# A change to a kernel

A Trainium2 kernel in Tile. Each change is traced through the code before it is run; then its result is given, and at the end why.

## The inputs

From the reference program:

~~~python
D_MODEL = 1024
BATCH = 1
SEQ = 2048
DEPTH = 1
PLE_DIM = 256
D_MIX = D_MODEL
W_GRP = D_MIX // 4
N_HEADS_GRP = 4
HEAD_DIM = W_GRP // N_HEADS_GRP
GMLP_CHUNK = 128
RGLRU_CONV = 4
RGLRU_C = 8.0
HGRN_CHUNK = 64
POOL_WINDOWS = (2, 4, 8, 16)
D_FF = 2816
FFN_CONV = 3
EPS = 1e-6
COLS_A = 2 * W_GRP
COLS_B = 2 * W_GRP
COLS_C = 4 * W_GRP
COLS_D = W_GRP
OFF_B = COLS_A
OFF_C = OFF_B + COLS_B
OFF_D = OFF_C + COLS_C
D_PROJ = OFF_D + COLS_D
kernel_name = "hymba_style_gmlp_rglru_hgrn2_pool_hybrid"
~~~

The reference program's inputs, by name, type and shape:

~~~text
x: float32 [1, 2048, 1024]
p: float32 [1, 1, 2048, 256]
norm1_g: float32 [1, 1024]
w_in: float32 [1, 1024, 2304]
a_ln_g: float32 [1, 256]
a_ln_b: float32 [1, 256]
a_ws: float32 [1, 4, 128, 128]
a_bs: float32 [1, 4, 128]
b_conv_w: float32 [1, 4, 256]
b_conv_b: float32 [1, 256]
b_wa: float32 [1, 4, 64, 64]
b_ba: float32 [1, 256]
b_wx: float32 [1, 4, 64, 64]
b_bx: float32 [1, 256]
b_lam: float32 [1, 256]
c_lb: float32 [1, 256]
c_norm_g: float32 [1, 64]
d_w: float32 [1, 4, 64, 64]
d_scale: float32 [1, 256]
w_out: float32 [1, 1024, 1024]
norm2_g: float32 [1, 1024]
w_up: float32 [1, 1024, 5632]
ffn_conv_w: float32 [1, 3, 5632]
ffn_conv_b: float32 [1, 5632]
w_down: float32 [1, 2816, 1024]
norm3_g: float32 [1, 1024]
w_pe: float32 [1, 256, 1024]
w_pg: float32 [1, 1024, 1024]
final_g: float32 [1024]
~~~

## The kernel

This version passes the check below. Parts that the changes do not touch are left out, as marked.

~~~python
import itertools
from contextlib import ExitStack
from types import SimpleNamespace
import numpy as np
import concourse.bass as bass
import concourse.tile as tile
from concourse import mybir
from concourse.masks import make_identity
from concourse._compat import with_exitstack
F32 = mybir.dt.float32
F32R = mybir.dt.float32r
BF16 = mybir.dt.bfloat16
# ... lines 13 to 16 left out
P = 128
D = 1024
KD = 8
C = 512
NT = 4
FF = 2816
NJ = FF // P
EPS = 1e-6
ZCOL = dict(f0=1280, f1=1408, q0=1024, q1=1152, xb0=512, xb1=640, d0=2048, d1=2176,
            gb0=768, gb1=896, g0=1792, g1=1920, u0=0, u1=128)
ZB = list(ZCOL)
W_Z = {n: i for i, n in enumerate(ZB)}
W_IV = 14
W_OUT = W_IV + 4
W_UP = W_OUT + 8
W_DN = W_UP + 2 * NJ
W_PG = W_DN + NJ
W_PE = W_PG + 8
W_ALL = W_PE + 2
CN = {}
_n = 0
for _name, _w in (("g1", 8), ("g2", 8), ("g3", 8), ("cw", 8), ("cb", 2), ("ba", 2), ("bx", 2), ("lam", 2),
                  ("clb", 2), ("cng", 1), ("ds", 2), ("lg", 2), ("lb", 2), ("fg", 8), ("fw", 132), ("fb", 44)):
# ... lines 40 to 59 stand in the diff
    mhalf = cst.tile([P, 16], F32, tag="mhalf", name="mhalf")
    G.memset(mhalf, -0.5)
    ones = cst.tile([P, P], F32, tag="ones", name="ones")
    V.memset(ones, 1.0)
    onesr = cst.tile([P, P], F32R, tag="onesr", name="onesr")
    V.tensor_copy(onesr, ones)
    def cc(name, i=0, n=1):
        return col[:, CN[name] + i:CN[name] + i + n]
    ctx.enter_context(tc.manual_schedule(engines={nc.tensor.engine}))
    order = []
    for c in range(NCH):
        order += [W_Z[n] for n in ("f0", "f1", "q0", "q1")] + [W_IV + i for i in range(4)]
        order += [W_Z[n] for n in ("xb0", "xb1", "d0")]
# ... lines 73 to 126 stand in the diff
    def w_take(expect):
        wpos[2] += 1
        i, hi, lo = wq.pop(0)
# ... lines 130 to 136 stand in the diff
        S.activation(hi, src, AF.Copy)
        lo = mk(name + "l")
        (eng or G).tensor_tensor(lo, src, hi.bitcast(F32), op=ALU.subtract)
        return hi, lo
    def block_k(ps, w, hT, k, terms=((1, 0), (0, 1), (0, 0))):
        ks = slice(k * P, (k + 1) * P)
        for i, (a, b) in enumerate(terms):
            T.matmul(ps, w[a][:, ks], hT[k][b], start=(k == 0 and i == 0), stop=(k == KD - 1 and i == 2))
    def block(wi, hT):
        wh, wl = w_next(wi)
        ps = pm.tile([P, C], F32, tag="mm", name="mm")
        for k in range(KD):
            block_k(ps, (wh, wl), hT, k)
        return ps
    def moving(acc, wi, act, first, last, tokens=False, ts=slice(0, C)):
        wh, wl = w_next(wi)
        for i in range(4):
            for k in range(2):
                ah, al = (a[:, ts] for a in act[k])
                f, l = first and k == 0, last and k == 1
                sl = slice(i * P, (i + 1) * P)
                if tokens:
                    wsl = slice(k * C, (k + 1) * C)
                    T.matmul(acc[i], al[:, sl], wh[:, wsl], start=f, stop=False)
                    T.matmul(acc[i], ah[:, sl], wl[:, wsl], start=False, stop=False)
                    T.matmul(acc[i], ah[:, sl], wh[:, wsl], start=False, stop=l)
                else:
                    wsl = slice(k * C + i * P, k * C + (i + 1) * P)
                    T.matmul(acc[i][:, ts], wl[:, wsl], ah, start=f, stop=False)
                    T.matmul(acc[i][:, ts], wh[:, wsl], al, start=False, stop=False)
                    T.matmul(acc[i][:, ts], wh[:, wsl], ah, start=False, stop=l)
    def acc4(n=NT):
# ... lines 169 to 177 stand in the diff
            G.tensor_tensor(sq, xb, xb, op=ALU.mult)
        else:
            S.activation(sq, xb, AF.Square)
        if N.n:
            V.tensor_tensor(N.sum, N.sum, sq, op=ALU.add)
        N.n += 1
    def n_split(N, eng=None):
        N.hls = split(N.sum, "ns", eng, N.hl)
    def n_ss(N, whole=False, eng=None):
        nt = N.sums[0].shape[1] // P
        ps = px.tile([P, C], F32, tag="mx", name="mx")
        ms = sm.tile([P, nt], F32, tag="ms", name="ms")
        if N.hls:
            for i, t in enumerate(N.hls):
                T.matmul(ps, onesr, t, start=(i == 0), stop=(i == 1))
            dg = N.tmp().rearrange("p (a b) -> p a b", a=nt)
            V.tensor_tensor(dg, ps.rearrange("p (a b) -> p a b", a=nt),
                            ident.unsqueeze(1).broadcast_to([P, nt, P]), op=ALU.mult)
            V.tensor_reduce(ms, dg, axis=mybir.AxisListType.X, op=ALU.add)
            V.tensor_scalar(ms, ms, 1.0 / D, EPS, op0=ALU.mult, op1=ALU.add)
        else:
            for i in range(nt):
                for t in N.sums:
# ... lines 201 to 208 stand in the diff
            e.tensor_tensor(d, ident.unsqueeze(1).broadcast_to(sh), t.unsqueeze(2).broadcast_to(sh), op=ALU.mult)
            return d.rearrange("p a b -> p (a b)")
# ... lines 211 to 219 stand in the diff
        n = N.d[0][1].shape[1]
        ps = px.tile([P, C], F32, tag="mx", name="mx")[:, :n]
        for i, (o, d) in enumerate(N.d):
            T.matmul(ps, o, d, start=(i == 0), stop=(i == len(N.d) - 1))
        N.rb = ps
        if not psum:
            N.rb = N.rbt()[:, :n]
            S.activation(N.rb, ps, AF.Copy)
    def n_gain(N, xb, gname, k):
        a = N.tmp()
        V.scalar_tensor_tensor(a, xb, cc(gname, k), N.rb, op0=ALU.mult, op1=ALU.mult)
        return a
    def n_out(N, xb, gname, k, hkt=None, eng=None):
        return split(n_gain(N, xb, gname, k), "hT", eng, hkt)
    def gained(ps, g, name):
        hi = hkt(name + "h")
        S.activation(hi, ps, AF.Identity, scale=g)
        lo = hkt(name + "l")
        V.scalar_tensor_tensor(lo, ps, g, hi.bitcast(F32), op0=ALU.mult, op1=ALU.subtract)
# ... lines 239 to 246 stand in the diff
                t = xp.tile([P, 2, C], F32, tag="x", name="x")
                nc.sync.dma_start(t, src[c, :, 2 * i:2 * i + 2])
                xs += [t[:, 0], t[:, 1]]
            return xs
        xs0 = []
        for k in range(KD):
            if k % 2 == 0:
                t = xp.tile([P, 2, C], F32, tag="x", name="x")
            xs0.append(t[:, k % 2])
# ... lines 256 to 280 left out
        mf = xp.tile([P, 7, 64], F32, tag="xo", name="mf", bufs=4)
# ... lines 282 to 286 left out
        def half(name, shape=None, dt=F32):
            return m1.tile(shape or [P, C], dt, tag="half", name=name, bufs=3)
        def hs(h):
            return slice(h * 64, (h + 1) * 64)
        def n_new1(tag="qk"):
            sr = mt("s4", "nl", [P, 2, 16 + C])
            ta = mt("s2", "na", [P, 2, 16 + C])
            tb = mt(tag, "nb")
            tmp = itertools.cycle([ta[:, 0, :C], ta[:, 1, :C], tb[:, 0], tb[:, 1]])
            dg = iter([mt(f"kg{i}", "nd", [P, C], dt=F32R) for i in range(2)])
            hl = iter(())
            if tag == "qk":
                t = mt("xc", "ns", dt=F32R)
                hl = iter([t[:, 0], t[:, 1]])
            return n_new(lambda: sr[:, 0, :C], lambda: sr[:, 1, :C], lambda: next(tmp), lambda dt: next(dg),
                         lambda name: next(hl))
        def c_f(st, fb, ps=None):
# ... lines 304 to 312 left out
        def c_q(st, fb, ps=None):
# ... lines 314 to 320 left out
            for i in range(2):
                sl = slice(i * 256, (i + 1) * 256)
# ... lines 323 to 325 left out
            for i in range(2):
                sl = slice(i * 256, (i + 1) * 256)
# ... lines 328 to 378 left out
        def c_diag(st):
            st.al = sm.tile([P, 16], F32, tag="al", name="al")
# ... lines 381 to 389 left out
                ps = pa.tile([P, 2, 2, P], F32, tag="acc", name="acc")
# ... lines 391 to 394 left out
        def c_kv(st):
            st.s = []
            for i in range(2):
                pkv = pa.tile([P, 2, 2, P], F32, tag="acc", name="acc")
# ... lines 399 to 402 left out
                for n in range(2):
                    cur = sidx[0]
# ... lines 405 to 415 left out
                pso = pa.tile([P, 2, 2, P], F32, tag="acc", name="acc")
# ... lines 417 to 457 left out
        def c_out(st):
            for fb in range(2):
                pst = px.tile([P, C], F32, tag="mx", name="mx")
                for n in range(NT):
                    T.transpose(pst[:, n * P:(n + 1) * P], st.o[n // 2][:, n % 2, fb * P:(fb + 1) * P], ident)
                gs = st.gs[:, fb]
                V.scalar_tensor_tensor(gs, pst, hng, gs, op0=ALU.mult, op1=ALU.mult)
                st.mix[4 + fb] = split(gs, "mx", V)
# ... lines 466 to 531 left out
            return xp.tile([P, C], F32R, tag="xo", name=name, bufs=4)
# ... lines 533 to 556 left out
        def b_gates(st):
            t2 = mt("t2")
            ti = mt("ti")
# ... lines 560 to 565 left out
                ps = pa.tile([P, C], F32, tag="acc", name="acc")
# ... lines 567 to 569 left out
        def b_scan(st):
            t2, ti, xc = st.t2, st.ti, st.xc
# ... lines 572 to 596 left out
        def d_in(st, fb):
# ... lines 598 to 607 left out
            W = 16 + C
            s2 = mt("s2", shape=[P, 2, W])
            s4 = mt("s4", shape=[P, 2, W])
            st.pl = s2[:, :, 16:]
            lo, up = hs(0), hs(1)
# ... lines 613 to 616 left out
            first = half("first", [P, 2, 16]) if st.c == 0 else None
# ... lines 618 to 629 left out
                ps = pa.tile([P, C], F32, tag="acc", name="acc")
                bdmm(ps, 4 + fb, st.ps[fb])
                st.mix[6 + fb] = gained(ps, cc("ds", fb), "mx")
        with tc.manual_schedule(engines={nc.vector.engine, nc.scalar.engine}):
# ... lines 634 to 647 left out
            psf = [pa.tile([P, C], F32, tag="acc", name="acc") for _ in range(2)]
# ... lines 649 to 671 left out
            psq = [pm.tile([P, C], F32, tag="mm", name="mm")]
# ... lines 673 to 682 left out
            h1 = [split(a, "hT", V) for a in a01]
# ... lines 684 to 689 left out
            h1 += [n_out(N, xs0[k], "g1", k, eng=V) for k in (2, 3)]
            h1 += [n_out(N, xs0[k], "g1", k) for k in (4, 5)]
            c_q(st, 0, zs[2])
            scaled(3, psq[1])
            h1 += [n_out(N, xs0[k], "g1", k) for k in (6, 7)]
            c_q(st, 1, zs[3])
            V.tensor_copy(msk, mf)
            for h in range(4):
                G.affine_select(out=ws[:, h, :], in_=ws[:, h, :], pattern=[[1, P]], compare_op=ALU.is_ge, fill=0.0,
                                base=0, channel_multiplier=-1)
        bds = [c1.tile([P, 6 * P], F32R, tag=t, name=t) for t in ("bdh", "bdl")]
        S.activation(bds[0], bdr, AF.Copy)
# ... lines 702 to 712 stand in the diff
            blocks = [lambda kp=kp: iv(st, kp) for kp in range(4)]
            blocks += [lambda: b_conv(st, 0), lambda: b_conv(st, 1), lambda: d_in(st, 0)]
            for i, blk in enumerate(blocks):
                blk()
                if c or i > 1:
                    next(rest)()
# ... lines 719 to 737 left out
            a_sv(st, 0)
            b_scan(st)
            c_g(st, 0)
            a_sv(st, 1)
# ... lines 742 to 974 stand in the diff
                if ti and i == 3:
                    sums.append(t)
                else:
                    V.tensor_tensor(sums[0], sums[0], t, op=ALU.add)
            for i in range(4):
                for k in range(KD):
                    sl = slice(i * P, (i + 1) * P)
# ... lines 982 to 1001 stand in the diff
    x = A(x)[0]
    SEQ = x.shape[0]
    w_in, w_out, w_up, w_down, w_pe, w_pg = (A(t)[0] for t in (w_in, w_out, w_up, w_down, w_pe, w_pg))
    def blk(w, c0):
        return w.reshape(KD, P, -1)[:, :, c0:c0 + P].transpose(1, 0, 2).reshape(P, D)
    def mov(w, kp, c0):
        return w.reshape(-1, P, w.shape[1])[2 * kp:2 * kp + 2, :, c0:c0 + C].transpose(1, 0, 2).reshape(P, D)
    iv = np.concatenate([w_in[:, 1536:1792], w_in[:, 256:512]], axis=1)
    t = [blk(w_in, ZCOL[n]) for n in ZB]
    t += [mov(iv, kp, 0) for kp in range(4)]
    t += [mov(w_out, kp, hf * C) for hf in range(2) for kp in range(4)]
    t += [blk(w_up, j * P + e * FF) for j in range(NJ) for e in range(2)]
    t += [mov(w_down, kp, hf * C) for hf in range(2) for kp in range(NJ // 2)]
    t += [mov(w_pg, kp, hf * C) for hf in range(2) for kp in range(4)]
    t += [mov(w_pe, 0, hf * C) for hf in range(2)]
    wpk = np.stack(t)
# ... lines 1018 to 1038 left out
    for g, w in enumerate((2, 4, 8, 16)):
        invd[64 * (g % 2):64 * (g % 2) + 64, g // 2] = 1.0 / np.minimum(np.arange(1, 17), w).astype(np.float32)
    pT = A(p)[0, 0].reshape(SEQ, 2, P).transpose(2, 1, 0)
    xT = x.T.reshape(KD, P, SEQ // C, C).transpose(2, 1, 0, 3)
    r = dict(x=xT, pT=pT, wpk=wpk, cols=cols, bd=bd, wsT=wsT, bsr=bsr,
             masks=masks, invd=invd)
    return {k: np.ascontiguousarray(v) for k, v in r.items()}
_INS = ["x", "pT", "wpk", "cols", "bd", "wsT", "bsr", "masks", "invd"]
def kernel(**inputs):
# ... lines 1048 to 1054 stand in the diff
        arrays[f"in_{name}_dram"] = a
        args.append(nc.dram_tensor(f"in_{name}_dram", a.shape, mybir.dt.from_np(a.dtype), kind="ExternalInput").ap())
    shape = lay["x"].shape
    o = nc.dram_tensor("out_0_dram", shape, F32, kind="ExternalOutput").ap()
# ... lines 1059 to 1061 left out
    res = np.asarray(r.results[0]["out_0_dram"]).reshape(shape)
    return np.ascontiguousarray(res.transpose(0, 3, 2, 1)).reshape(1, shape[0] * C, D)
~~~

## The check

Each version is built for the chip and then run in the instruction-level simulator with its race detector on. The run must end, and the outputs must be finite and agree with the reference within bounds. A version can fail by a data race, a semaphore race, a deadlock, NaN or inf, wrong values, a read of memory that it has not written, or a refusal by the build. The simulator fills memory that was never written with NaN and refuses most reads of bytes that still belong to an earlier tile. Tile gives a tile its slot at its first write; tiles of one tag take their slots in the order in which the code first writes them, while other ready work may be reordered; a deadlock over slots is found when the kernel is built.

## Change 1, to the kernel above

~~~diff
--- before.py
+++ after.py
@@ -40,20 +40,20 @@
     CN[_name] = _n
     _n += _w
 NCOL = _n
-FFG = (4, 6, 6, 6)
 @with_exitstack
 def trunk(ctx: ExitStack, tc: tile.TileContext, x, pT, wpk, cols, bd, wsT, bsr, masks, invd, out):
     nc = tc.nc
     V, S, G, T = nc.vector, nc.scalar, nc.gpsimd, nc.tensor
     NCH = x.shape[0]
     cst = ctx.enter_context(tc.tile_pool(name="cst", bufs=1))
-    hk = ctx.enter_context(tc.tile_pool(name="hk", bufs=28))
     wp = ctx.enter_context(tc.tile_pool(name="wp", bufs=2))
     sm = ctx.enter_context(tc.tile_pool(name="sm", bufs=2))
     pm = ctx.enter_context(tc.tile_pool(name="pm", bufs=2, space=PSUM))
     pa = ctx.enter_context(tc.tile_pool(name="pa", bufs=4, space=PSUM))
     px = ctx.enter_context(tc.tile_pool(name="px", bufs=2, space=PSUM))
     x1d = tc.dram_tile([NCH, P, KD, C], F32, name="x1d")
+    actd = tc.dram_tile([NCH // 2, NJ, P, 2, C], F32, name="actd")
+    ppd = tc.dram_tile([NCH, KD, P, C], F32, name="ppd")
     col = cst.tile([P, NCOL], F32, tag="col", name="col")
     ident = cst.tile([P, P], F32, tag="ident", name="ident")
     make_identity(nc, ident)
@@ -73,54 +73,82 @@
         order += [W_Z[n] for n in (("d1", "gb0") if c else ("gb0", "d1"))]
         order += [W_Z[n] for n in ("gb1", "g0", "g1", "u0", "u1")]
         order += [W_OUT + hf * 4 + kp for hf in range(2) for kp in (3, 1, 2, 0)]
-    for c in range(NCH):
-        j0 = 0
-        for gi, g in enumerate(FFG):
-            ups = [W_UP + 2 * (j0 + j) + e for j in range(g) for e in range(2)]
-            dns = []
-            if gi:
-                gp = FFG[gi - 1]
-                dns = [W_DN + hf * (NJ // 2) + (j0 - gp) // 2 + kp for hf in range(2) for kp in range(gp // 2)]
-                order += ups[:2] + dns + ups[2:]
-            elif c:
-                order += ups[:4] + [W_PG + i for i in range(4)] + [W_PE] + [W_PG + 4 + i for i in range(4)] + [W_PE + 1] + ups[4:]
-            else:
-                order += ups
-            j0 += g
-        g = FFG[-1]
-        order += [W_DN + hf * (NJ // 2) + (j0 - g) // 2 + kp for hf in range(2) for kp in range(g // 2)]
-    order += [W_PE, W_PE + 1] + [W_PG + i for i in range(4)]
-    wq, wr = [], []
+    for pr in range(NCH // 2):
+        order += [W_PE, W_PE + 1] * 2 + [("u", j) for j in range(NJ)]
+        for th in range(2):
+            order += [W_DN + hf * (NJ // 2) + kp for hf in range(2) for kp in range(NJ // 2)]
+        for th in range(2):
+            order += [W_PG + hf * 4 + kp for hf in range(2) for kp in range(4)]
+    order = order[:-4]
+    wq, wr, hks = [], [], []
     wpos = [0, 0, 0]
+    def w_raw(i, parts=1):
+        raw = wp.tile([P, D], F32, tag="wr", name="wr", bufs=3)
+        w = D // parts
+        for n in range(parts):
+            nc.sync.dma_start(raw[:, n * w:(n + 1) * w], wpk[i, :, n * w:(n + 1) * w])
+        return raw
     def w_load(parts=1):
-        raw = wp.tile([P, D], F32, tag="wr", name="wr", bufs=2)
-        w = D // parts
-        for i in range(parts):
-            nc.sync.dma_start(raw[:, i * w:(i + 1) * w], wpk[order[wpos[0]], :, i * w:(i + 1) * w])
+        e = order[wpos[0]]
+        if isinstance(e, tuple):
+            wr.append([w_raw(W_UP + 2 * e[1] + i) for i in range(2)])
+        else:
+            wr.append(w_raw(e, parts))
         wpos[0] += 1
-        wr.append(raw)
-    def w_split(eng=None, parts=1):
-        raw = wr.pop(0)
-        n = wpos[1]
-        eng = eng or (V if (order[n] >= W_IV or n < 16) and n != 5 else G)
-        hi = wp.tile([P, D], F32R, tag="wh", name="wh", bufs=3)
-        lo = wp.tile([P, D], F32R, tag="wl", name="wl", bufs=3)
+    def w_tile(dt=F32R, name="wh"):
+        return wp.tile([P, D], dt, tag=name, name=name, bufs=4)
+    def w_hl(raw, parts=1, eng=None):
+        hi, lo = w_tile(name="wh"), w_tile(name="wl")
         w = D // parts
         for i in range(parts):
             S.activation(hi[:, i * w:(i + 1) * w], raw[:, i * w:(i + 1) * w], AF.Copy)
         for i in range(parts):
             sl = slice(i * w, (i + 1) * w)
-            eng.tensor_tensor(lo[:, sl], raw[:, sl], hi[:, sl].bitcast(F32), op=ALU.subtract)
-        wq.append((order[wpos[1]], hi, lo))
+            (eng or V).tensor_tensor(lo[:, sl], raw[:, sl], hi[:, sl].bitcast(F32), op=ALU.subtract)
+        return hi, lo
+    def w_up(g, v):
+        H = D // 2
+        a11, a12, a21, a22 = g[:, :H], g[:, H:], v[:, :H], v[:, H:]
+        x1 = w_hl(g)
+        sa = hks[1].tile([P, D], F32, tag="sw", name="sa", bufs=1)
+        s2, s1 = sa[:, :H], sa[:, H:]
+        V.tensor_tensor(s1, a21, a22, op=ALU.add)
+        V.tensor_tensor(s2, s1, a11, op=ALU.subtract)
+        x2 = w_hl(sa)
+        V.tensor_tensor(s2, a12, s2, op=ALU.subtract)
+        V.tensor_tensor(s1, a11, a21, op=ALU.subtract)
+        hl = [hks[1].tile([P, H], F32R, tag=t, name=t, bufs=1) for t in ("w5h", "w5l")]
+        S.activation(hl[0], a22, AF.Copy)
+        V.tensor_tensor(hl[1], a22, hl[0].bitcast(F32), op=ALU.subtract)
+        x3 = w_hl(sa)
+        def part(x, i):
+            return tuple(t[:, i * H:(i + 1) * H] for t in x)
+        return dict(A11=part(x1, 0), A12=part(x1, 1), S2=part(x2, 0), S1=part(x2, 1), S4=part(x3, 0),
+                    S3=part(x3, 1), A22=tuple(hl))
+    def w_split(eng=None, parts=1):
+        raw = wr.pop(0)
+        n = wpos[1]
+        if isinstance(order[n], tuple):
+            wq.append((order[n], w_up(*raw), None))
+        else:
+            eng = eng or (V if (order[n] >= W_IV or n < 16) and n != 5 else G)
+            wq.append((order[n],) + w_hl(raw, parts, eng))
         wpos[1] += 1
     def w_load_to(n):
         while wpos[0] < len(order) and wpos[0] < n:
             w_load()
     def w_ahead(eng=None):
-        while wpos[1] < len(order) and wpos[1] < wpos[2] + 3:
+        def ready():
+            n = wpos[1]
+            if n == len(order):
+                return False
+            u = isinstance(order[n], tuple)
+            return n < wpos[2] + (2 if u else 3) and (not u or len(hks) > 1)
+        while ready():
             w_load_to(wpos[1] + 1)
             w_split(eng)
-        w_load_to(wpos[1] + 2)
+        n = wpos[1]
+        w_load_to(n + (1 if n < len(order) and isinstance(order[n], tuple) else 2))
     def w_next(expect):
         w_ahead()
         return w_take(expect)
@@ -130,7 +158,7 @@
         assert i == expect, (i, expect)
         return hi, lo
     def hkt(name):
-        return hk.tile([P, C], F32R, tag="hk", name=name)
+        return hks[0].tile([P, C], F32R, tag="hk", name=name)
     def split(src, name, eng=None, mk=None):
         mk = mk or hkt
         hi = mk(name + "h")
@@ -169,9 +197,13 @@
         return [pa.tile([P, C], F32, tag="acc", name="acc") for _ in range(n)]
     def acc2():
         return [pm.tile([P, C], F32, tag="mm", name="mm") for _ in range(2)]
+    banks = itertools.cycle((0, 0, 0, 0, 1, 1, 0, 0, 0, 0, 1, 1))
+    def acc6():
+        return [(pm.tile([P, C], F32, tag="mm", name="mm") if next(banks) else
+                 pa.tile([P, C], F32, tag="acc", name="acc")) for _ in range(4)]
     def n_new(nsum, rb, tmp, diag, hl=None):
         t = nsum()
-        return SimpleNamespace(sum=t, sums=[t], hl=hl, hls=None, rbt=rb, tmp=tmp, diag=diag, n=0)
+        return SimpleNamespace(sum=t, sums=[t], hl=hl, hls=None, rbt=rb, tmp=tmp, diag=diag, n=0, rtag="rs", late=False)
     def n_sq(N, xb, pool=False):
         sq = N.tmp() if N.n else N.sum
         if pool:
@@ -201,8 +233,13 @@
                     T.matmul(ps[:, i:i + 1], t[:, i * P:(i + 1) * P], ones[:, 0:1], start=(t is N.sums[0]),
                              stop=(t is N.sums[-1]))
             V.tensor_scalar(ms, ps[:, :nt], 1.0 / D, EPS, op0=ALU.mult, op1=ALU.add)
-        r = sm.tile([P, nt], F32, tag="rs", name="rs")
-        G.tensor_tensor(r, ms, mhalf[:, :nt], op=ALU.pow)
+        N.r = sm.tile([P, nt], F32, tag=N.rtag, name="rs", bufs=NCH if N.rtag == "rx" else 2)
+        G.tensor_tensor(N.r, ms, mhalf[:, :nt], op=ALU.pow)
+        if not N.late:
+            n_diag(N, whole, eng)
+    def n_diag(N, whole=False, eng=None, tag="r"):
+        r = N.r
+        nt = r.shape[1]
         sh = [P, nt, P]
         def diag(t, e, dt):
             d = N.diag(dt)[:, :nt * P].rearrange("p (a b) -> p a b", a=nt)
@@ -211,9 +248,9 @@
         if whole:
             N.d = [(ones, diag(r, V, F32))]
             return
-        rh = sm.tile([P, nt], F32R, tag="rh", name="rh")
+        rh = sm.tile([P, nt], F32R, tag=tag + "h", name="rh")
         V.tensor_copy(rh, r)
-        rl = sm.tile([P, nt], F32, tag="rl", name="rl")
+        rl = sm.tile([P, nt], F32, tag=tag + "l", name="rl")
         V.tensor_tensor(rl, r, rh.bitcast(F32), op=ALU.subtract)
         N.d = [(onesr, diag(rh.bitcast(F32), V, F32R)), (onesr, diag(rl, eng or G, F32R))]
     def n_rb(N, psum=False):
@@ -239,8 +276,10 @@
         return hi, lo
     with ExitStack() as st:
         c1 = st.enter_context(tc.tile_pool(name="c1", bufs=1))
+        hk = st.enter_context(tc.tile_pool(name="hk", bufs=28))
         xp = st.enter_context(tc.tile_pool(name="xp", bufs=4))
         m1 = st.enter_context(tc.tile_pool(name="m1", bufs=1))
+        hks.append(hk)
         def load1(src, c):
             xs = []
             for i in range(4):
@@ -702,11 +741,13 @@
         G.tensor_tensor(bds[1], bdr, bds[0].bitcast(F32), op=ALU.subtract)
         carry = SimpleNamespace(hb=halo_b, hprev=hprev, hd=halo_d)
         sidx = [0]
+        NX = []
         for c in range(NCH):
             if c:
                 st = SimpleNamespace(c=c, h1=h1, mix=[None] * 8, gg=[])
                 for fb in range(2):
                     c_f(st, fb)
+                n_ss(NX[c - 1])
                 for fb in range(2):
                     c_q(st, fb)
             rest = iter([lambda i=i: c_level(st, i) for i in range(7)])
@@ -742,233 +783,303 @@
             c_o(st)
             b_out(st)
             c_g(st, 1)
-            xs = load1(x, c + 1) if c + 1 < NCH else load1(x1d, 0)
-            N = n_new1()
-            for k in range(KD):
-                n_sq(N, xs[k])
-            n_split(N)
+            more = c + 1 < NCH
+            if more:
+                xs = load1(x, c + 1)
+                N = n_new1()
+                for k in range(KD):
+                    n_sq(N, xs[k])
+                n_split(N)
             a_u(st, 0)
             a_u(st, 1)
             c_norm(st)
             h1 = []
-            gn = "g1" if c + 1 < NCH else "g2"
-            steps = [lambda: c_out(st), lambda: n_ss(N), lambda: n_rb(N)]
-            steps += [lambda ks=ks: h1.extend([n_out(N, xs[k], gn, k) for k in ks])
-                      for ks in ((0, 1), (2, 3), (4, 5), (6,), (7,))]
+            steps = [lambda: c_out(st)]
+            if more:
+                steps += [lambda: n_ss(N), lambda: n_rb(N)]
+                steps += [lambda ks=ks: h1.extend([n_out(N, xs[k], "g1", k) for k in ks])
+                          for ks in ((0, 1), (2, 3), (4, 5), (6,), (7,))]
+            NX.append(n_new(lambda: sm.tile([P, C], F32, tag="xsum", name="xsum", bufs=1), None, lambda: half("xsq"), None))
+            NX[c].rtag, NX[c].late = "rx", True
             for hf in range(2):
                 acc = acc4() if hf == 0 else acc2() + acc4(2)
                 for i, kp in enumerate((3, 1, 2, 0)):
                     moving(acc, W_OUT + hf * 4 + kp, st.mix[2 * kp:2 * kp + 2], kp == 3, kp == 0)
-                    steps.pop(0)()
+                    if steps:
+                        steps.pop(0)()
                 for i in range(4):
                     k = hf * 4 + i
                     xo = xp.tile([P, C], F32, tag="xo", name="xo", bufs=4)
                     nc.sync.dma_start(xo, x[c, :, k])
                     V.tensor_tensor(xo, xo, acc[i], op=ALU.add)
                     nc.sync.dma_start(x1d[c, :, k], xo)
-        h2first = h1
+                    n_sq(NX[c], xo)
     with ExitStack() as st:
         c2 = st.enter_context(tc.tile_pool(name="c2", bufs=1, reuse_waits="tile"))
+        hks.append(c2)
+        st.enter_context(tc.manual_schedule(engines={nc.sync.engine}))
+        NP = NCH // 2
         hal = c2.tile([P, 2 * NJ, 2], F32, tag="hal", name="hal")
         G.memset(hal, 0.0)
-        def load2(c):
+        def At(name, shape=(P, 2, C), dt=F32):
+            return c2.tile(list(shape), dt, tag="A", name=name, bufs=5)
+        def Ht(name, shape=(P, 2, C), dt=F32):
+            return c2.tile(list(shape), dt, tag="hx", name=name, bufs=28)
+        def tt(name, dt=F32, tag="t", bufs=5):
+            return c2.tile([P, C], dt, tag=tag, name=name, bufs=bufs)
+        def nd(dt):
+            return tt("nd", dt, "nd", 2)
+        def n_new2():
+            return n_new(lambda: tt("nsum", F32, "ns", 2), lambda: tt("rb", F32, "rb", 3), lambda: tt("nt"), nd,
+                         lambda name: tt(name, F32R))
+        def hl2(src, mk, eng=None, name="h"):
+            hi = mk(name + "h", dt=F32R)
+            S.activation(hi, src, AF.Copy)
+            lo = mk(name + "l", dt=F32R)
+            (eng or V).tensor_tensor(lo, src, hi.bitcast(F32), op=ALU.subtract)
+            return hi, lo
+        def halves(hl):
+            return [tuple(t[:, i] for t in hl) for i in range(2)]
+        def load_p(c):
+            raw = wp.tile([P, 2, C], F32, tag="wr", name="pr", bufs=3)
+            nc.sync.dma_start(raw, pT[:, :, c * C:(c + 1) * C])
+            return halves(hl2(raw, lambda name, dt: wp.tile([P, 2, C], dt, tag="w" + name[-1], name=name, bufs=4), name="p"))
+        def pe_product(c, pt):
+            for hf in range(2):
+                acc = acc6()
+                moving(acc, W_PE + hf, pt, True, True)
+                for i in range(4):
+                    t = tt("pe")
+                    if i % 2:
+                        V.tensor_copy(t, acc[i])
+                    else:
+                        S.activation(t, acc[i], AF.Copy)
+                    nc.sync.dma_start(ppd[c, hf * 4 + i], t)
+        def rb_pair(pr):
+            rbp = c2.tile([P, 2, C], F32, tag="rbp", name="rbp", bufs=1)
+            for i in range(2):
+                N = NX[2 * pr + i]
+                N.diag = nd
+                N.rbt = lambda i=i: rbp[:, i]
+                n_diag(N, False, V, "rx")
+                n_rb(N)
+            return rbp
+        def h2_kb(pr, kb, rbp, ops, mk):
+            rows = []
+            for k in (kb, kb + 4):
+                r = mk("hr")
+                nc.sync.dma_start(r, x1d[2 * pr:2 * pr + 2, :, k].rearrange("c p t -> p c t"))
+                V.scalar_tensor_tensor(r, r, cc("g2", k), rbp, op0=ALU.mult, op1=ALU.mult)
+                rows.append(r)
+            b1, b2 = rows
+            b11 = Ht("b11", dt=F32R)
+            S.activation(b11[:, 0], b1[:, 0], AF.Copy)
+            V.tensor_tensor(b11[:, 1], b1[:, 0], b11[:, 0].bitcast(F32), op=ALU.subtract)
+            ops["B11"].append((b11[:, 0], b11[:, 1]))
+            for n, o in zip(("B21", "B22"), halves(hl2(b2, Ht, V, "b2"))):
+                ops[n].append(o)
+            ta = mk("ta")
+            V.tensor_tensor(ta[:, 0], b1[:, 1], b1[:, 0], op=ALU.subtract)
+            V.tensor_tensor(b1[:, 1], b2[:, 1], b1[:, 1], op=ALU.subtract)
+            V.tensor_tensor(ta[:, 1], b2[:, 1], ta[:, 0], op=ALU.subtract)
+            V.tensor_tensor(b1[:, 0], b2[:, 0], ta[:, 1], op=ALU.subtract)
+            for n, o in zip(("T1", "T2"), halves(hl2(ta, Ht, V, "ta"))):
+                ops[n].append(o)
+            for n, o in zip(("T4", "T3"), halves(hl2(b1, Ht, G, "tb"))):
+                ops[n].append(o)
+        def new_ops():
+            return {n: [] for n in ("B11", "B21", "B22", "T1", "T2", "T3", "T4")}
+        def prod(ps, w, h, first, last):
+            for kb in range(4):
+                ks = slice(kb * P, (kb + 1) * P)
+                for n, (a, b) in enumerate(((1, 0), (0, 1), (0, 0))):
+                    T.matmul(ps, w[a][:, ks], h[kb][b], start=(first and kb == 0 and n == 0),
+                             stop=(last and kb == 3 and n == 2), skip_group_check=True)
+        def acc1():
+            return pa.tile([P, C], F32, tag="acc", name="acc")
+        def up(pr, j, ops, pend):
+            w = w_next(("u", j))[0]
+            rows = []
+            for e in range(2):
+                rows.append(At("cr", (P, 2 + 2 * C)))
+            cg, cv = rows
+            lt, rt = slice(2, 2 + C), slice(2 + C, 2 + 2 * C)
+            def halo(r, e, after):
+                with tc.issue_after(after.ins):
+                    S.activation(r[:, :2], hal[:, 2 * j + e], AF.Copy)
+            a = pm.tile([P, C], F32, tag="mm", name="mm")
+            prod(a, w["A11"], ops["B11"], True, False)
+            halo(cg, 0, S.activation(cg[:, lt], a, AF.Copy))
+            if pend:
+                pend()
+            b = acc1()
+            prod(b, w["A12"], ops["B21"], True, True)
+            V.tensor_tensor(cg[:, lt], cg[:, lt], b, op=ALU.add)
+            prod(a, w["S2"], ops["T2"], False, False)
+            S.activation(cg[:, rt], a, AF.Copy)
+            e = acc1()
+            prod(e, w["S1"], ops["T1"], True, False)
+            prod(a, w["S3"], ops["T3"], False, True)
+            halo(cv, 1, S.activation(cv[:, lt], a, AF.Copy))
+            V.tensor_tensor(cv[:, rt], cv[:, lt], e, op=ALU.add)
+            c = acc1()
+            prod(c, w["A22"], ops["T4"], True, True)
+            V.tensor_tensor(cv[:, lt], cv[:, lt], c, op=ALU.add)
+            def conv(r, e):
+                ch = j + e * NJ
+                w0, w1, w2 = (cc("fw", t * 44 + ch) for t in range(3))
+                if pr + 1 < NP:
+                    G.tensor_copy(hal[:, 2 * j + e], r[:, 2 * C:])
+                y = At("y", (P, 2 * C))
+                S.activation(y, r[:, 2:], AF.Identity, bias=cc("fb", ch), scale=w2)
+                V.scalar_tensor_tensor(y, r[:, 1:1 + 2 * C], w1, y, op0=ALU.mult, op1=ALU.add)
+                V.scalar_tensor_tensor(y, r[:, 0:2 * C], w0, y, op0=ALU.mult, op1=ALU.add)
+                return y
+            yv = conv(cv, 1)
+            def finish():
+                prod(e, w["S4"], ops["B22"], False, True)
+                V.tensor_tensor(cg[:, rt], cg[:, rt], e, op=ALU.add)
+                yg = conv(cg, 0)
+                S.activation(yg, yg, AF.Gelu_apprx_tanh)
+                V.tensor_tensor(yg, yg, yv, op=ALU.mult)
+                nc.sync.dma_start(actd[pr, j], yg.rearrange("p (a b) -> p a b", a=2))
+            return finish
+        def load_x(pr, th):
             xt = []
             for i in range(4):
-                t = c2.tile([P, 2, C], F32, tag="x2", name="x2", bufs=8)
-                nc.sync.dma_start(t, x1d[c, :, 2 * i:2 * i + 2])
+                t = Ht("x2")
+                nc.sync.dma_start(t, x1d[2 * pr + th, :, 2 * i:2 * i + 2])
                 xt.append(t)
-            return xt, [t[:, e] for t in xt for e in range(2)]
-        def n_new2():
-            def al(tag, name, bufs):
-                return lambda dt=F32: c2.tile([P, C], dt, tag=tag, name=name, bufs=bufs)
-            return n_new(al("nl", "nsum", 4), al("nl", "rb", 4), al("nt", "nt", 4), al("nd", "nd", 2),
-                         lambda name: al("nt", name, 4)(F32R))
-        def hkx(name):
-            return c2.tile([P, C], F32R, tag="hx", name=name, bufs=4)
-        def up(j, h, side=()):
-            ys = []
+            return dict(c=2 * pr + th, xt=xt, xs=[t[:, e] for t in xt for e in range(2)])
+        def act_piece(pr, th, kp):
+            raw = At("ar")
+            nc.sync.dma_start(raw, actd[pr, 2 * kp:2 * kp + 2, :, th].rearrange("j p t -> p j t"))
+            return halves(hl2(raw, At, name="a"))
+        def stream(wi, n, piece, sides, acc=None):
+            acc = acc or acc6()
+            nxt = piece(0)
+            for kp in range(n):
+                cur, nxt = nxt, piece(kp + 1) if kp + 1 < n else None
+                moving(acc, wi + kp, cur, kp == 0, kp == n - 1)
+                for f in sides.get(kp, ()):
+                    f()
+            return acc
+        def down(pr, th, sides):
+            X = SimpleNamespace(N=n_new2())
+            sides[0].setdefault(2, []).append(lambda: X.__dict__.update(load_x(pr, th)))
+            for mh in range(2):
+                acc = stream(W_DN + mh * (NJ // 2), NJ // 2, lambda kp: act_piece(pr, th, kp), sides[mh])
+                for i in range(4):
+                    xv = X.xs[mh * 4 + i]
+                    V.tensor_tensor(xv, xv, acc[i], op=ALU.add)
+                    n_sq(X.N, xv)
+            n_split(X.N, V)
+            return X
+        def h3_piece(X, kp, mk=At):
+            a = At("h3")
             for e in range(2):
-                jj = 2 * j + e
-                ch = j + e * NJ
-                ps = block(W_UP + jj, h)
-                y = c2.tile([P, C], F32, tag="y", name="y", bufs=4)
-                w0, w1, w2 = (cc("fw", t * 44 + ch) for t in range(3))
-                S.activation(y, ps, AF.Identity, bias=cc("fb", ch), scale=w2)
-                V.scalar_tensor_tensor(y[:, 1:], ps[:, :C - 1], w1, y[:, 1:], op0=ALU.mult, op1=ALU.add)
-                V.scalar_tensor_tensor(y[:, 2:], ps[:, :C - 2], w0, y[:, 2:], op0=ALU.mult, op1=ALU.add)
-                V.scalar_tensor_tensor(y[:, 0:2], hal[:, jj], w0, y[:, 0:2], op0=ALU.mult, op1=ALU.add)
-                V.scalar_tensor_tensor(y[:, 0:1], hal[:, jj, 1:2], w1, y[:, 0:1], op0=ALU.mult, op1=ALU.add)
-                V.tensor_copy(hal[:, jj], ps[:, C - 2:])
-                if e < len(side):
-                    side[e]()
-                ys.append(y)
-            S.activation(ys[0], ys[0], AF.Gelu_apprx_tanh)
-            V.tensor_tensor(ys[0], ys[0], ys[1], op=ALU.mult)
-            hi = c2.tile([P, C], F32R, tag="act", name="acth", bufs=14)
-            S.activation(hi, ys[0], AF.Copy)
-            lo = c2.tile([P, C], F32R, tag="act", name="actl", bufs=14)
-            V.tensor_tensor(lo, ys[0], hi.bitcast(F32), op=ALU.subtract)
-            return hi, lo
-        def down(xs, acts, j0, side=(), N=None):
-            g = len(acts)
-            side = list(side)
-            for hf in range(2):
-                acc = acc4()
-                for kp in range(g // 2):
-                    moving(acc, W_DN + hf * (NJ // 2) + j0 // 2 + kp, acts[2 * kp:2 * kp + 2], kp == 0,
-                           kp == g // 2 - 1)
-                    if side:
-                        side.pop(0)()
-                for i in range(4):
-                    xv = xs[hf * 4 + i]
-                    V.tensor_tensor(xv, xv, acc[i], op=ALU.add)
-                    if N is not None:
-                        n_sq(N, xv)
-        def pe_product(hf, pt):
-            acc = acc4()
-            moving(acc, W_PE + hf, pt, True, True)
-            return acc
-        def tail(xs, h3, pt, side=()):
-            side = list(side)
-            N = n_new2()
-            for hf in range(2):
-                acc = acc4()
-                for kp in range(4):
-                    moving(acc, W_PG + hf * 4 + kp, h3[2 * kp:2 * kp + 2], kp == 0, kp == 3)
-                    if side:
-                        side.pop(0)()
-                tg = []
-                for i in range(4):
-                    t = c2.tile([P, C], F32, tag="tg", name="tg", bufs=4)
-                    S.activation(t, acc[i], AF.Tanh, scale=0.5)
-                    tg.append(t)
-                ppe = pe_product(hf, pt)
-                for i in range(4):
-                    xv = xs[hf * 4 + i]
-                    V.scalar_tensor_tensor(tg[i], tg[i], 1.0, ppe[i], op0=ALU.add, op1=ALU.mult)
-                    V.scalar_tensor_tensor(xv, tg[i], 0.5, xv, op0=ALU.mult, op1=ALU.add)
-                    n_sq(N, xv)
-            n_split(N, V)
-            return N
-        def fin(c, N, xt, ks, ts=slice(0, C)):
+                V.scalar_tensor_tensor(a[:, e], X.xs[2 * kp + e], cc("g3", 2 * kp + e), X.N.rb, op0=ALU.mult, op1=ALU.mult)
+            return halves(hl2(a, mk, name="h3"))
+        def gate(xv, t, pe, sq):
+            V.scalar_tensor_tensor(t, t, 1.0, pe, op0=ALU.add, op1=ALU.mult)
+            V.scalar_tensor_tensor(xv, t, 0.5, xv, op0=ALU.mult, op1=ALU.add)
+            sq(xv)
+        def load_pe(X, k):
+            t = tt("pl", F32, "pl", 2)
+            nc.sync.dma_start(t, ppd[X.c, k])
+            return t
+        def gates(X, mh, sides, piece=None):
+            def make(kp):
+                if kp < 2 and mh:
+                    return X.h3[kp]
+                p = h3_piece(X, kp, Ht if kp < 2 else At)
+                X.h3.append(p)
+                return p
+            if mh == 0:
+                X.h3 = []
+            acc = stream(W_PG + mh * 4, 4, piece or make, sides)
+            for i in range(4):
+                k = mh * 4 + i
+                t = tt("tg")
+                S.activation(t, acc[i], AF.Tanh, scale=0.5)
+                gate(X.xs[k], t, load_pe(X, k), lambda xv: n_sq(X.NF, xv))
+        def fin(X, N, ks, ts=slice(0, C)):
             for k in ks:
                 for e in range(2):
-                    xv = xt[k][:, e, ts]
+                    xv = X.xt[k][:, e, ts]
                     V.scalar_tensor_tensor(xv, xv, cc("fg", 2 * k + e), N.rb, op0=ALU.mult, op1=ALU.mult)
-                nc.sync.dma_start(out[c, :, 2 * k:2 * k + 2, ts], xt[k][:, :, ts])
-        def load_p(c):
-            res = []
-            for k in range(2):
-                raw = c2.tile([P, C], F32, tag="y", name="pr", bufs=4)
-                nc.sync.dma_start(raw, pT[:, k, c * C:(c + 1) * C])
-                hi = c2.tile([P, C], F32R, tag="ph", name="ph", bufs=4)
-                S.activation(hi, raw, AF.Copy)
-                lo = c2.tile([P, C], F32R, tag="ph", name="pl", bufs=4)
-                V.tensor_tensor(lo, raw, hi.bitcast(F32), op=ALU.subtract)
-                res.append((hi, lo))
-            return res
-        def h3_k(pv, h3, ks):
-            for k in ks:
-                h3.append(n_out(pv.N, pv.xs[k], "g3", k, hkx if k < 2 else hkt))
-        prev = None
-        xt, xs = load2(0)
-        h2 = h2first
-        for c in range(NCH):
-            acts, j0 = None, 0
-            for gi, g in enumerate(FFG):
-                new = []
-                for j in range(g):
-                    side = []
-                    if gi == 0 and prev is not None and j < 2:
-                        if j == 0:
-                            h3 = []
-                            side = [lambda: n_ss(prev.N), lambda: (n_rb(prev.N), h3_k(prev, h3, range(2)))]
-                        else:
-                            side = [lambda: h3_k(prev, h3, range(2, 4)), lambda: h3_k(prev, h3, range(4, 6))]
-                    new.append(up(j0 + j, h2, side))
-                    if j == 0 and acts is not None:
-                        down(xs, acts, j0 - len(acts))
-                    if gi == 0 and prev is not None:
-                        if j == 1:
-                            NF = tail(prev.xs, h3, prev.pt, [lambda: h3_k(prev, h3, range(6, 8))])
-                        if j == 2:
-                            n_ss(NF)
-                        if j == 3:
-                            n_rb(NF)
-                            fin(prev.c, NF, prev.xt, range(4))
-                acts = new
-                j0 += g
-                if gi == 2 and c + 1 < NCH:
-                    nxt, nxs = load2(c + 1)
-                    N2 = n_new2()
-                    for k in range(KD):
-                        n_sq(N2, nxs[k])
-                    n_split(N2)
-            nh2, side = [], []
-            if c + 1 < NCH:
-                n_ss(N2)
-                def h2_k(ks):
-                    for k in ks:
-                        nh2.append(n_out(N2, nxs[k], "g2", k))
-                side = [lambda: None, lambda: n_rb(N2)] + [lambda ks=(2 * i, 2 * i + 1): h2_k(ks) for i in range(4)]
-            pt = load_p(c)
-            N3 = n_new2()
-            down(xs, acts, j0 - len(acts), side, N3)
-            prev = SimpleNamespace(c=c, xt=xt, xs=xs, N=N3, pt=pt)
-            if c + 1 < NCH:
-                xt, xs, h2 = nxt, nxs, nh2
+                nc.sync.dma_start(out[X.c, :, 2 * k:2 * k + 2, ts], X.xt[k][:, :, ts])
+        ops = new_ops()
+        pend = None
+        for pr in range(NP):
+            last = pr + 1 == NP
+            mk = Ht if pr else At
+            if pr == 0:
+                pts = [load_p(i) for i in range(2)]
+                for i in range(2):
+                    pe_product(i, pts[i])
+                    if i == 0:
+                        n_ss(NX[NCH - 1])
+                        rbp = rb_pair(0)
+                for kb in range(4):
+                    h2_kb(pr, kb, rbp, ops, At)
+            else:
+                for kb in (2, 3):
+                    h2_kb(pr, kb, rbp, ops, At)
+                pts = [load_p(2 * pr + i) for i in range(2)]
+                for i in range(2):
+                    pe_product(2 * pr + i, pts[i])
+                    if i == 0:
+                        n_ss(prev.NF)
+                        n_rb(prev.NF)
+                        fin(prev, prev.NF, range(4))
+            for j in range(NJ):
+                pend = up(pr, j, ops, pend)
+            pend()
+            pend = None
+            nops = new_ops()
+            more = not last
+            box = SimpleNamespace(rbp=None)
+            def rb_next():
+                box.rbp = rb_pair(pr + 1)
+            X0 = down(pr, 0, [{2: [rb_next], 5: [lambda: h2_kb(pr + 1, 0, box.rbp, nops, Ht)]} if more else {}, {}])
+            s = {1: [lambda: n_ss(X0.N)], 3: [lambda: n_rb(X0.N)]}
+            if more:
+                s[6] = [lambda: h2_kb(pr + 1, 1, box.rbp, nops, Ht)]
+            X1 = down(pr, 1, [s, {}])
+            X0.NF = n_new2()
+            gates(X0, 0, {1: [lambda: n_ss(X1.N)], 3: [lambda: n_rb(X1.N)]})
+            gates(X0, 1, {})
+            n_split(X0.NF, V)
+            X1.NF = n_new2()
+            s = {1: [lambda: n_ss(X0.NF)], 2: [lambda: (n_rb(X0.NF), fin(X0, X0.NF, range(4)))]}
+            if not last:
+                gates(X1, 0, s)
+                gates(X1, 1, {})
+                n_split(X1.NF, V)
+                prev, ops, rbp = X1, nops, box.rbp
+        X, NF = X1, X1.NF
+        h3, wt = [], []
+        def h3_stay(kp):
+            h3.extend(h3_piece(X, kp, Ht))
+            return h3[-2:]
+        def w_stay(i):
+            raw = w_raw(W_PG + 4 + i)
+            wt.extend(halves(hl2(raw.rearrange("p (a b) -> p a b", a=2), Ht, V, "wt")))
+        for i in range(4):
+            s.setdefault(i, []).append(lambda i=i: w_stay(i))
+        gates(X, 0, s, h3_stay)
         pe = []
-        for _ in range(4):
-            t = c2.tile([P, 2, C], F32, tag="x2", name="pe", bufs=8)
+        for i in range(2):
+            t = Ht("pe")
+            for e in range(2):
+                nc.sync.dma_start(t[:, e], ppd[X.c, 4 + 2 * i + e])
             pe += [t[:, 0], t[:, 1]]
-        xs, N3 = prev.xs, prev.N
-        u3, h3 = [], []
-        for hf in range(2):
-            acc = pe_product(hf, prev.pt)
-            u3 += [gained(xs[k], cc("g3", k), "u3") for k in range(4 * hf, 4 * hf + 4)]
-            for i in range(4):
-                V.tensor_copy(pe[hf * 4 + i], acc[i])
-        n_ss(N3)
-        NF = n_new2()
-        def gate(k, t, ts, sq):
-            xv = xs[k][:, ts]
-            V.scalar_tensor_tensor(t, t, 1.0, pe[k][:, ts], op0=ALU.add, op1=ALU.mult)
-            V.scalar_tensor_tensor(xv, t, 0.5, xv, op0=ALU.mult, op1=ALU.add)
-            sq(xv)
-        def tgt():
-            return c2.tile([P, C], F32, tag="tg", name="tg", bufs=4)
-        wt = []
-        def w_stay(i):
-            raw = wp.tile([P, D], F32, tag="wr", name="wr", bufs=2)
-            nc.sync.dma_start(raw, wpk[W_PG + 4 + i])
-            for k in range(2):
-                n = len(wt)
-                mk = hkw if n < 7 else lambda name: c2.tile([P, C], F32R, tag="y", name=name, bufs=4)
-                wt.append(split(raw[:, k * C:(k + 1) * C], "wt", V if n < 4 else G, mk))
-        def hkw(name):
-            return c2.tile([P, C], F32R, tag="act", name=name, bufs=14)
-        acc = acc4()
-        for kp in range(4):
-            moving(acc, W_PG + kp, u3[2 * kp:2 * kp + 2], kp == 0, kp == 3)
-            if kp == 0:
-                n_rb(N3)
-            h3_k(prev, h3, range(2 * kp, 2 * kp + 2))
-            for i in ((), (0, 1), (2,), (3,))[kp]:
-                w_stay(i)
-        tg = []
-        for i in range(4):
-            tg.append(tgt())
-            V.tensor_tensor(tg[i], acc[i], N3.rb, op=ALU.mult)
-        for i in range(4):
-            S.activation(tg[i], tg[i], AF.Tanh, scale=0.5)
-        for i in range(4):
-            gate(i, tg[i], slice(0, C), lambda xv: n_sq(NF, xv))
         acc = acc2() + acc4(2)
-        NH = []
         for ti in range(2):
             ts = slice(ti * 256, ti * 256 + 256)
             sums = [NF.sum[:, ts]]
-            NH.append(SimpleNamespace(sums=sums, hls=None, rbt=NF.rbt, diag=NF.diag))
+            NT_ = SimpleNamespace(sums=sums, hls=None, rbt=NF.rbt, diag=NF.diag, rtag="rs", late=False)
             def sq(xv):
                 t = NF.tmp()[:, ts]
                 S.activation(t, xv, AF.Square)
@@ -982,20 +1093,22 @@
                     for j, (a, b) in enumerate(((1, 0), (0, 1), (0, 0))):
                         T.matmul(acc[i][:, ts], wt[k][a][:, sl], h3[k][b][:, ts], start=(k == 0 and j == 0),
                                  stop=(k == KD - 1 and j == 2))
-                t = tgt()[:, ts]
+                t = tt("tg")[:, ts]
                 S.activation(t, acc[i][:, ts], AF.Tanh, scale=0.5)
-                gate(4 + i, t, ts, sq)
+                gate(X.xs[4 + i][:, ts], t, pe[i][:, ts], sq)
                 if ti and i == 0:
-                    n_ss(NH[0])
+                    n_ss(N0)
                 if ti and i == 1:
-                    n_rb(NH[0])
-                    fin(prev.c, NH[0], xt, range(2), slice(0, 256))
+                    n_rb(N0)
+                    fin(X, N0, range(2), slice(0, 256))
                 if ti and i == 2:
-                    fin(prev.c, NH[0], xt, range(2, 4), slice(0, 256))
-        N = NH[1]
+                    fin(X, N0, range(2, 4), slice(0, 256))
+            if ti == 0:
+                N0 = NT_
+        N = NT_
         n_ss(N, True)
         n_rb(N, True)
-        fin(prev.c, N, xt, range(4), ts)
+        fin(X, N, range(4), ts)
 def layout(x, p, norm1_g, w_in, a_ln_g, a_ln_b, a_ws, a_bs, b_conv_w, b_conv_b, b_wa, b_ba, b_wx, b_bx, b_lam, c_lb,
            c_norm_g, d_w, d_scale, w_out, norm2_g, w_up, ffn_conv_w, ffn_conv_b, w_down, norm3_g, w_pe, w_pg, final_g):
     A = lambda t: np.asarray(t)
@@ -1048,7 +1161,7 @@
     import concourse.bacc as bacc
     from concourse.bass_utils import run_bass_kernel_spmd
     lay = layout(**inputs)
-    nc = bacc.Bacc("TRN2", target_bir_lowering=False, num_devices=1)
+    nc = bacc.Bacc("TRN2", target_bir_lowering=False, num_devices=1, dynamic_dma_scratch_size=1024)
     arrays, args = {}, []
     for name in _INS:
         a = lay[name]
~~~

### Trace

1. Hunks in order.
- `hk` moves into the first phase; DRAM tiles `actd` and `ppd` are added.
- The weight order is rebuilt per chunk pair, with `("u", j)` entries. Tags `wr` (3), `wh` and `wl` (4 each) grow; `w_up` forms seven operands, using `sw`, `w5h`, `w5l`.
- `hkt` goes through `hks[0]`; `acc6` rotates `pa` and `pm` banks.
- `n_ss` is split, with `n_diag` and tag `rx`.
- Phase 1 gains `NX` sums; `g2` normalisation leaves it.
- Phase 2 is rewritten: tags `A` (5), `hx` (28), `t` (5), `nd`, `ns`, `rb`, `rbp`, `pl`; the sync engine is in program order.
- The end part uses `w_stay`, `h3_stay`, `N0`; `dynamic_dma_scratch_size=1024`.

2. Is the seven-product algebra right? `w_up` gives S1=A21+A22, S2=S1-A11, S4=A12-S2, S3=A11-A21; the second `w_hl(sa)` precedes the overwrite of `s2`, the third follows. `part(x2, 0)` is S2 and `part(x3, 0)` is S4, matching `s2 = sa[:, :H]`. In `h2_kb`, T1=B12-B11, T3=B22-B12, T2=B22-T1, and `b1[:, 0]` becomes B21-T2, the negated usual T4. `b11` is taken before that overwrite. In `up`: cg left = P1+P2; cg right = P1+P6, then plus P5+P3 in `finish`; cv right = P1+P6+P7+P5; cv left = P1+P6+P7+P4', with a plus, as the negated T4 requires. All four quadrants agree.

3. Layout: `blk` puts contraction block k in columns k*128, so `g[:, :512]` is k 0..3, and rows `kb`, `kb + 4` pair with it. `prod` slices 128 by 128 weights and 512 moving columns, one bank.

4. Accumulation. `a` starts with `first=True`, is copied by ScalarE, then S2 and S3 add without start. The Trainium skill's PSUM page says bits stay set until another first matmul covers that bank, and that a synchronised mid-group read is allowed. `a` owns its `mm` bank, `e` its own `acc` bank; other starts go to other tiles. The reads are ordered by tile dependencies, so no conflict follows.

5. Name capture: `e` is first the loop index, later `e = acc1()`. `halo` and `conv` have their own parameter `e`; `finish` sees the PSUM tile. `conv(cv, 1)` and `conv(cg, 0)` use the proper `hal` slots, and `r[:, 2 * C:]` is the last two tokens. The halo is read in `up` before `conv` overwrites it.

6. PSUM slots in `up`: b, e, c per trip on four `acc` slots. b0,e0,c0 take three, b1 the fourth; `pend()` precedes b1 in PE order and retires e0. No cycle.

7. `A` slots (5): first writes run cg0, cv0, yv0, cg1, yg0, cv1, yv1. At yg0 the live ones are cg0, yv0, cg1, yg0, with cv0 freed by its conv. Five suffice. In `stream`, ar0, ah0, al0, ar1, ah1 fill five and al1 reuses ar0, whose readers are done. Later pieces reuse ah0/al0 after the first `moving`.

8. `wh` slots (4) against the lookahead. During `up(j)`, x1..x3 of j and x3 of j-1 are live. x1 of j+1 needs `finish` of j-1, x2 needs A12 of j, x3 needs S1 of j: all earlier PE work than their use. `w5h` with one buffer waits for A22 of j; Scalar and Vector are not held in program order here, so this does not block the copies of `a`.

9. Sync order against `wr` (3). `v` of j+2 waits for the last read of `g` of j+1, which waits for x2 of j+1, which waits for A12 of j. The store `actd[pr, j-1]` stands behind it. Does A12 of j need that store? Its inputs are x1 of j, `b` and the order after S4 of j-1; the store frees only yg of j-1. No loop.

10. Entry to the pair: at the last W_OUT two PE weights are split and two raws are loaded. `load_p` then takes the third `wr` slot, the second `pr` reusing the first one's after its split; `wh` holds PE0, PE1, ph0, ph1. This relies on allocation from the free pool. The next split waits for the first `moving`, which needs nothing later. `v0` waits for that split, before the `ppd` stores, which the first `moving` does not need. At the end of the trips, DN0 waits for x3 of trip 20, released in trip 21.

11. `hx` (28): each kb adds 7, so 28 in `up`. During `down` and `gates`: x2 8, next operands 14, early h3 4, making 26, plus three temporary rows earlier. On pair 1, kb 2 and 3 bring operands to 28 while `prev` holds 4: suspected deadlock. Four first writes of kb 3 must wait for `fin(prev, prev.NF, range(4))`. That needs `pe_product`, `n_ss`, `n_rb` and output stores; none uses `hx` or `A`, and the kb 3 loads go into `A` (3 of 5), so sync is not stuck. The PE reaches the operands only in `up`. It resolves. The last pair: 8 h3, 8 wt, 2 pe, 8 x2 = 26.

12. `t` (5): two split sums may stay held over a `pe_product`, leaving three for eight evacuations; enough. `pl` (2) waits on gates whose weights were loaded earlier in sync order.

13. Norms. `xsum` has one buffer; `n_ss(NX[c - 1])` comes before the next chunk's squares, and the last is in phase 2, `sm` being still open. `rx` has NCH slots. `rbp` pair 1 is written after kb 3 of pair 0. `NT_` carries `rtag` and `late`. `order[:-4]` drops just what `w_stay` loads itself. `X.N.rb` is set before each `gates`.

14. Space in phase 2, bytes: `hx` 114688, `A` 5*4128=20640, `t` 10240, `nd` 4096, `ns` 4096, `rb` 6144, `rbp` 4096, `sw` 4096, `w5` 4096, `pl` 4096, `hal` 352: 176640. `wp` 45056, printed constants 2532 or so, `xsum` 2048, small tiles about 576: about 226860. With 229376 less 1024 the limit is about 228200, if the scratch argument counts bytes per partition. It fits by about 1.3 KB; left-out lines could add small tiles, and the phase 1 total cannot be formed.

15. Legality: GpSimd touches only SBUF (`hal`, `b1` residues); each Vector op has at most one PSUM input. DRAM rearranges are on the DRAM side with dim 0 partitions in SBUF.

16. Weighing: no certain fault appears. The riskiest access is the kb 3 operand writes into full `hx`, closed by `fin(prev, prev.NF, range(4))` needing none of them; the narrow space is the remaining doubt. A pass is forecast.

Verdict before the run: it passes the check (chance of passing: 77 in 100).

### Result

The version passed the check. It also gave the right result on a Trainium2 chip.

## Why change 1 passed

A near version deadlocked:

~~~text
DeadlockException: Deadlock detected!
Tile tbl_12143 (needed by I-12144, InstTensorTensor from kernel.py::839) is waiting for a slot of tag 'hx' of pool 'c2' (bufs=28); all of that tag's slots are held by b11_10682, b11_12097, b11_12124, b11_9753, b2h_10685, b2h_12100, b2h_12127, b2h_9756, b2l_10687, b2l_12102, b2l_12129, b2l_9758, tah_10695, tah_12110, tah_12137, tah_9766, tal_10697, tal_12112, tal_12139, tal_9768, tb_12132, tbh_10699, tbh_12114, tbh_12141, tbh_9770, tbl_10701, tbl_12116, tbl_9772.
[cut]
~~~

From that version to this one (the hunks that bear on the fault; 3 others are left out):

~~~diff
--- before.py
+++ after.py
@@ -879,12 +879,12 @@
             for n, o in zip(("B21", "B22"), halves(hl2(b2, Ht, V, "b2"))):
                 ops[n].append(o)
-            ta, tb = mk("ta"), mk("tb")
+            ta = mk("ta")
             V.tensor_tensor(ta[:, 0], b1[:, 1], b1[:, 0], op=ALU.subtract)
+            V.tensor_tensor(b1[:, 1], b2[:, 1], b1[:, 1], op=ALU.subtract)
             V.tensor_tensor(ta[:, 1], b2[:, 1], ta[:, 0], op=ALU.subtract)
-            V.tensor_tensor(tb[:, 0], b2[:, 1], b1[:, 1], op=ALU.subtract)
-            V.tensor_tensor(tb[:, 1], b2[:, 0], ta[:, 1], op=ALU.subtract)
+            V.tensor_tensor(b1[:, 0], b2[:, 0], ta[:, 1], op=ALU.subtract)
             for n, o in zip(("T1", "T2"), halves(hl2(ta, Ht, V, "ta"))):
                 ops[n].append(o)
-            for n, o in zip(("T3", "T4"), halves(hl2(tb, Ht, G, "tb"))):
+            for n, o in zip(("T4", "T3"), halves(hl2(b1, Ht, G, "tb"))):
                 ops[n].append(o)
         def new_ops():
@@ -1018,8 +1026,8 @@
             else:
                 for kb in (2, 3):
-                    h2_kb(pr, kb, rbp, ops, Ht)
+                    h2_kb(pr, kb, rbp, ops, At)
+                pts = [load_p(2 * pr + i) for i in range(2)]
                 for i in range(2):
-                    pt = load_p(2 * pr + i, At)
-                    pe_product(2 * pr + i, pt)
+                    pe_product(2 * pr + i, pts[i])
                     if i == 0:
                         n_ss(prev.NF)
~~~

The tightest place is `hx` while pair 1's operands are completed. Each `h2_kb` keeps seven `hx` tiles (`b11`, `b2h`, `b2l`, `tah`, `tal`, `tbh`, `tbl`) until `up`, so four calls need 4 × 7 = 28, exactly `bufs=28`. No slot remains for a source row.

The near version called `h2_kb(pr, kb, rbp, ops, Ht)` for `kb in (2, 3)`, so its rows were in `hx` too. Its message lists 27 operand tiles and `tb_12132`, while `tbl_12143` waits. By the code, `tbl` is the residue computed from `tb`, so `tb` cannot be released until `tbl` is written: the instruction waits for a slot held by its own source. The message does not print that instruction's inputs, but the names and `hl2` make the pair clear.

Here the call is `h2_kb(pr, kb, rbp, ops, At)`: `hr`, `hr` and `ta` take three of the five `A` slots, and `b1` is overwritten in place of `tb`. The in-place edit alone would leave `b1` as the source in `hx`, so the `At` call is the line that decides (not run apart). The four `x2` tiles of `prev` go through `fin(prev, prev.NF, range(4))`, which takes no new `hx` slot. The rule comes from the code's counts and the message. The simulator and a chip run both passed.

The trace in hindsight. The forecast was right. Step 11 decided it: it counted 28 operands plus four tiles of `prev`, found that four first writes of kb 3 must wait for `fin`, and placed the kb 3 rows in `A` (3 of 5). It used that placement to show that the sync loads are not stuck; it did not state that a single source row left in `hx` would have made 29, which is what the near version's message shows. The result settles the doubt of step 14 about space, where left-out lines could add to the total and the meaning of the scratch argument was a guess, and the reliance of step 10 on slots coming from a free pool.

To carry over. When tiles that must all stay live fill a tag exactly, check that the temporary that the last of them is computed from takes its slot from another tag; a source in the same tag cannot be freed before its last result has a slot.
